# A change to a kernel

A Trainium2 kernel in raw Bass for eight cores. Each change is traced through the code before it is run; then its result is given, and at the end why.

## The inputs

From the reference program:

~~~python
D_MODEL = 1024
BATCH = 1
SEQ = 512
DEPTH = 1
N_META = 16
N_HEADS = 16
N_KV_HEADS = 4
HEAD_DIM = 64
Q_GROUP = N_HEADS // N_KV_HEADS
WINDOW = 128
BLOCK = 128
SSM_WIDTH = D_MODEL // 2
SSM_GROUP_CH = 16
SSM_GROUPS = SSM_WIDTH // SSM_GROUP_CH
SSM_STATE = 64
N_DIR = 2
DT_MIN = 1e-3
DT_MAX = 1e-1
D_FF = 2816
EPS = 1e-6
NEG = -1e30
ATTN_Q = N_HEADS * HEAD_DIM
ATTN_KV = N_KV_HEADS * HEAD_DIM
SPLITS = [ATTN_Q, ATTN_Q + ATTN_KV, ATTN_Q + 2 * ATTN_KV,
          ATTN_Q + 2 * ATTN_KV + SSM_WIDTH,
          ATTN_Q + 2 * ATTN_KV + SSM_WIDTH + D_MODEL]
IN_COLS = ATTN_Q + 2 * ATTN_KV + SSM_WIDTH + 2 * D_MODEL
kernel_name = "hybrid_s5_swa_macaron_encoder"
~~~

The reference program's inputs, by name, type and shape, before any split over the cores:

~~~text
x: float32 [1, 512, 1024]
meta_tokens: float32 [16, 1024]
ffn1_norm: float32 [1, 1024]
ffn1_w_gate: float32 [1, 1024, 2816]
ffn1_w_up: float32 [1, 1024, 2816]
ffn1_w_down: float32 [1, 2816, 1024]
mix_norm: float32 [1, 1024]
w_in: float32 [1, 1024, 4096]
ssm_lam_re: float32 [1, 2, 32, 64]
ssm_lam_im: float32 [1, 2, 32, 64]
ssm_log_dt: float32 [1, 2, 32]
ssm_b_re: float32 [1, 2, 32, 64, 16]
ssm_b_im: float32 [1, 2, 32, 64, 16]
ssm_c_re: float32 [1, 2, 32, 16, 64]
ssm_c_im: float32 [1, 2, 32, 16, 64]
ssm_d: float32 [1, 512]
ssm_w_glu: float32 [1, 512, 512]
attn_sink: float32 [1, 16]
w_branch_ssm: float32 [1, 512, 1024]
w_branch_attn: float32 [1, 1024, 1024]
w_out: float32 [1, 1024, 1024]
ffn2_norm: float32 [1, 1024]
ffn2_w_gate: float32 [1, 1024, 2816]
ffn2_w_up: float32 [1, 1024, 2816]
ffn2_w_down: float32 [1, 2816, 1024]
final_norm: float32 [1024]
~~~

## The kernel

This version passes the check below. Parts that the changes do not touch are left out, as marked.

~~~python
import math
from contextlib import ExitStack
import numpy as np
import concourse.bass as bass
from concourse import mybir
F32 = mybir.dt.float32
F32R = mybir.dt.float32r
ALU = mybir.AluOpType
ACT = mybir.ActivationFunctionType
AX = mybir.AxisListType
CORES = 8
P = 128
D = 1024
KD = D // P
SEQ, META = 512, 16
T = META + SEQ
# ... lines 17 to 19 left out
REST = T - FULL * P
FF = 2816
KF = FF // P
FH = KF // 2
HALF = T // 2
EPS = 1e-6
HALVES = [slice(0, KD // 2), slice(KD // 2, KD)]
HEADS, KVH, DH, QG = 16, 4, 64, 4
WINDOW = 128
AHEAD = OWN + WINDOW
BLOCKS = (T - WINDOW - AHEAD) // OWN + 1
# ... lines 31 to 33 left out
GROUPS, STATE, CH = 32, 64, 16
SSM = GROUPS * CH
KS = SSM // P
GB = P // CH
CHUNK = 8
NCH = T // CHUNK
OCH = OWN // CHUNK
PCH = 72
COL_Q, COL_K, COL_V = 0, HEADS * DH, (HEADS + KVH) * DH
COL_U = (HEADS + 2 * KVH) * DH
COL_GS = COL_U + SSM
COL_GA = COL_GS + D
GELU_CUBIC = 0.044715
GELU_SCALE = GELU_CUBIC * 2.0 * math.sqrt(2.0 / math.pi)
# ... lines 48 to 58 stand in the diff
def c_down(half, m):
    return half * (FH + KD) + FH + m
C_U = 2 * (FH + KD)
C_K = C_U + 2
C_V = C_K + 1
C_Q = C_V + 1
C_GATE = C_Q + 4
C_GLU = C_GATE + 8
C_BA = C_GLU + 1
# ... lines 68 to 76 left out
ACC_BANK = [2, 3, 3, 3, 3, 3, 3, 1, 2, 3, 0, 1, 2] + [j % 2 for j in range(UP2)] + [2, 3]
TR_BANK = [4, 4, 3, 3, 3, 3, 5, 6, 7, 6, 7, 4, 5] + [4 + j % 2 for j in range(UP2)] + [6, 7]
BLOCK_END = ([C_Q + 2 * n + 1 for n in range(6)] + [C_GLU, C_BA + 1, C_BA + 3, C_BS, C_BS + 1, C_OUT + 2, C_OUT + 3]
             + [C_UP2 + 2 * j + 1 for j in range(UP2)] + [C_END - 1] * 2)
# ... lines 81 to 86 stand in the diff
S_HI = S_ADDED + ADDED
S_X = S_HI + 2
S_MORE = S_X + 1
S_SCAN = S_MORE + 2
# ... lines 91 to 97 stand in the diff
    free = {n: OPENED.get(n, n - SLOTS) for n in range(N_SLOTS)}
    for c in range(C_END):
        n = min(range(SLOTS if c < C_Q else N_SLOTS), key=lambda n: free[n])
        assert free[n] < c
        slot.append(n)
        before.append(last.get(n, OPENED[n] if n in (S_HI, S_HI + 1, S_X) else None))
# ... lines 104 to 106 left out
DIST_AFTER = BEFORE.index(C_V)
# ... lines 108 to 112 left out
class Chain:
    def __init__(self, eng, sem):
        self.eng, self.sem, self.n = eng, sem, 0
    def __call__(self, ins):
        self.n += 1
        ins.then_inc(self.sem, 1)
        self.eng.wait_ge(self.sem, self.n)
def after(eng, sem, n):
    if n > 0:
        eng.wait_ge(sem, n)
def build(nc, tokens, key_distance, ssm_mask, ffn1_norm, ffn1_w_gate, ffn1_w_up, ffn1_w_down, mix_norm, w_in,
# ... lines 124 to 126 left out
    with ExitStack() as ctx:
        def sb(name, shape, dt=F32, stack=ctx):
            return stack.enter_context(nc.sbuf_tensor(name, shape, dt))
# ... lines 130 to 147 left out
        dist_area = over_x(T)
# ... lines 149 to 153 left out
        u_own = over_x(GROUPS, OCH)
        row_pick = over_x(4, OCH)
        group_pick = over_x(4)
        with ExitStack() as s0:
            ring = sb("ring", [P, SLOTS, CW], stack=s0)
        ring_lo = sb("ring_lo", [P, SLOTS, CW], F32R)
        with ExitStack() as s0:
            wh = sb("wh", [P, 2, CW], F32R, s0)
        wh_slot = sb("wh_slot", [P, 2, CW])
        ident = sb("ident", [P, P])
# ... lines 164 to 166 left out
        dskip = sb("dskip", [P, KS])
        own_group = sb("own_group", [P, GB, CH])
        rstd_b = sb("rstd_b", [P, T])
        rcol = sb("rcol", [P, FULL + 3])
        var = sb("var", [P, FULL + 1])
        expo = sb("expo", [P, 1])
        first_copy = sb("first_copy", [P, 1])
# ... lines 174 to 179 stand in the diff
        ssum, sq = sums[:, 0:T], sums[:, T:2 * T]
        phase = sums[:].rearrange("p (q g k) -> p q g k", q=2, g=GB)
        diag = sb("diag", [P, FULL + 1, P])
        rk = diag[0:1, 0, :]
        raw_row = diag[:].rearrange("p t n -> p (t n)")
# ... lines 185 to 220 stand in the diff
            sin_ = sb("sin_", [P, 2, 2, GB, NCH], stack=s2)
            tu = sb("tu", [P, 2, 2, GB, OCH], stack=s2)
            sx = sb("sx", [P, 2, 2, GB, OCH], stack=s2)
            kT = sb("kT", [P, 2, T], stack=s2)
            vt = sb("vt", [P, KTILES, KVH * DH], stack=s2)
            mx = sb("mx", [P, TILES], stack=s2)
            negm = sb("negm", [P, TILES], stack=s2)
            sk = sb("sk", [P, TILES], stack=s2)
# ... lines 229 to 238 stand in the diff
            sig = sb("sig", [P, KS, OWN], stack=s2)
            ysf = sb("ysf", [P, KS, OWN], stack=s2)
            mg = sb("mg", [P, 2, 2, KD // 2, OWN], stack=s2)
            sqo = sb("sqo", [P, KD, OWN], stack=s2)
            yas = sb("yas", [P, KD, OWN], stack=s2)
            f1 = sb("f1", [P, 2, 4 * OWN], stack=s2)
            ssq_o = sb("ssq_o", [P, OWN], stack=s2)
# ... lines 246 to 256 stand in the diff
        toep_dram = nc.dram_tensor("toep_kept", [KS, CHUNK, CH, GB, P], F32, kind="Internal").ap()
        u_dram = nc.dram_tensor("u_regroup", [KS, GB, CH, CHUNK, NCH], F32, kind="Internal").ap()
        x_loaded = [sem("x_loaded0"), sem("x_loaded1")]
# ... lines 260 to 264 left out
        w_hi, w_lo, chunk_done = sem("w_hi"), sem("w_lo"), sem("chunk_done")
# ... lines 266 to 271 left out
        (ssm_in, ct_mm, ct_ev, bb_ready, w1t_ready, w1t_mm, w1_ev, phase_ready, kernels_ready, lag_mm, lag_ev,
         krow_mm, krow_ev, lag0_ready, w1_kept, cp_kept, phase_kept, toep_kept) = (sem(n) for n in (
            "ssm_in", "ct_mm", "ct_ev", "bb_ready", "w1t_ready", "w1t_mm", "w1_ev", "phase_ready", "kernels_ready",
            "lag_mm", "lag_ev", "krow_mm", "krow_ev", "lag0_ready", "w1_kept", "cp_kept", "phase_kept", "toep_kept"))
# ... lines 276 to 278 left out
        w1_in, cp_in, toep_in, phase_in = ([sem(f"{n}{par}") for par in (0, 1)] for n in (
            "w1_in", "cp_in", "toep_in", "phase_in"))
        decay_ready = sem("decay_ready")
        (sin_mm, sin_ev, sx_ready, u_own_ready, y_mm, y_rows, y_turned, y_ev, gelu_arg, gelu_exp, z_ready, picks_made
# ... lines 283 to 290 left out
        own = [{k: sem(f"own_{k}_{n}") for k in ("sq_ready", "ssq_mm", "var_ready", "rstd_ready", "xn_ready")}
# ... lines 292 to 295 left out
        F, B = slice(0, STATE), slice(STATE, P)
        def tile(t):
            return slice(t * P, min((t + 1) * P, T))
# ... lines 299 to 314 left out
        def key_pieces(row):
            blocks = row[..., AHEAD:AHEAD + BLOCKS * OWN].rearrange("p (b n) -> p b n", n=OWN)[:, :, 0:META]
            return row[..., 0:AHEAD], blocks, row[..., T - WINDOW:T]
        def of_keys(row):
            blocks = row[..., AHEAD:KEYS - WINDOW].rearrange("p (b n) -> p b n", n=META)
            return row[..., 0:AHEAD], blocks, row[..., KEYS - WINDOW:KEYS]
# ... lines 321 to 340 stand in the diff
            return ring_lo[:, SLOT[c]]
        def value_at(t):
            return (4 + t // 2, t % 2 * KVH * DH)
# ... lines 344 to 348 left out
        def _(sp):
            def weight_chunk(c, parts, first_half=None):
                if BEFORE[c] is not None:
                    sp.wait_ge(chunk_done, BEFORE[c] + 1)
                elif S_ADDED <= SLOT[c] < S_HI:
                    all_kept(sp)
                elif S_MORE <= SLOT[c] < S_SCAN:
                    sp.wait_ge(sin_mm, 2 * KS)
                elif S_SCAN <= SLOT[c] < S_KEYS:
                    sp.wait_ge(y_mm, KS)
                elif SLOT[c] == S_KEYS:
                    sp.wait_ge(pv_mm, TILES)
                if first_half is not None:
                    sp.dma_start(*first_half).then_inc(half_loaded, 16)
                for dst, src in parts:
                    sp.dma_start(dst, src).then_inc(w_loaded[SLOT[c]], LOAD // len(parts))
                if c == DIST_AFTER:
                    for b in (0, 1):
                        for dst, src in zip(of_keys(dist[b * OWN:(b + 1) * OWN, :]), key_pieces(key_distance)):
                            sp.dma_start(dst, src).then_inc(dist_in, 16)
            def cols_of(c, first, n, w, k0, nk, col):
                return (raw(c)[:, first:first + nk * n].rearrange("p (k n) -> p k n", k=nk),
                        kview(w)[:, k0:k0 + nk, col:col + n])
            for half in (0, 1):
                cols = slice(half * D // 2, (half + 1) * D // 2)
                sp.dma_start(x_nat[0:REST, FULL, cols], tokens[FULL * P:T, cols]).then_inc(x_loaded[half], 16)
                sp.dma_start(x_nat[:, 0:FULL, cols], tokens[0:FULL * P, cols].rearrange("(t p) n -> p t n", p=P)
                             ).then_inc(x_loaded[half], 16)
            for half in (0, 1):
                for f in range(half * FH, (half + 1) * FH):
                    c = c_up(f)
                    parts = [cols_of(c, 0, P, ffn1_w_gate[0], 0, KD, f * P),
                             cols_of(c, KD * P, P, ffn1_w_up[0], 0, KD, f * P)]
                    if c == 0:
                        weight_chunk(c, parts[1:], parts[0])
                    else:
                        weight_chunk(c, parts)
                for m in range(KD):
                    c = c_down(half, m)
# ... lines 388 to 402 stand in the diff
                    c = C_BA + 2 * n + a
                    weight_chunk(c, [cols_of(c, 0, 512, w_branch_attn[0], 4 * a, 4, n * 512)])
            for n in (0, 1):
                c = C_BS + n
                weight_chunk(c, [cols_of(c, 0, 512, w_branch_ssm[0], 0, KS, n * 512)])
            for k in (0, 1):
                for n in (0, 1):
                    c = C_OUT + 2 * k + n
                    weight_chunk(c, [cols_of(c, 0, 512, w_out[0], 4 * k, 4, n * 512)])
            for j in range(UP2 - 1):
                for k in (0, 1):
                    c = C_UP2 + 2 * j + k
                    weight_chunk(c, [cols_of(c, 0, 512, (ffn2_w_gate[0], ffn2_w_up[0])[j % 2], 4 * k, 4, j // 2 * 512)])
            for k in (0, 1):
                c = C_UP2 + 2 * (UP2 - 1) + k
                rows = raw(c).rearrange("p (k q n) -> p k q n", k=4, q=2)
                weight_chunk(c, [(rows[:, :, q, :], kview(w)[:, 4 * k:4 * k + 4, WIDE * 512:FF])
                                 for q, w in enumerate((ffn2_w_gate[0], ffn2_w_up[0]))])
            for j in range(KF // 2):
                c = C_DOWN2 + j
                if c < C_END - 1:
                    weight_chunk(c, [cols_of(c, 0, D, ffn2_w_down[0], 2 * j, 2, 0)])
                else:
                    weight_chunk(c, [cols_of(c, D, D, ffn2_w_down[0], 2 * j + 1, 1, 0)],
                                 cols_of(c, 0, D, ffn2_w_down[0], 2 * j, 1, 0))
            for h, part in enumerate(HALVES):
                sp.wait_ge(own[1]["xn_ready"], h + 1)
# ... lines 430 to 432 left out
        def _(pool):
# ... lines 434 to 460 left out
            step(pool.memset(ident[:], 0.0))
            step(pool.affine_select(out=ident[:], in_=ident[:], compare_op=ALU.not_equal, fill=1.0, base=0,
# ... lines 463 to 471 left out
            step(pool.affine_select(out=own_group[:], in_=own_group[:], compare_op=ALU.is_ge, fill=0.0, base=0,
                                    pattern=[[-CH, GB], [0, CH]], channel_multiplier=1))
            step(pool.affine_select(out=own_group[:], in_=own_group[:], compare_op=ALU.is_ge, fill=0.0, base=CH - 1,
                                    pattern=[[CH, GB], [0, CH]], channel_multiplier=-1))
# ... lines 476 to 480 left out
            pool.tensor_copy(lam_raw[:, 2], dt_raw.unsqueeze(2).to_broadcast([GROUPS, 2, STATE])
# ... lines 482 to 484 left out
                pool.tensor_tensor(rcol[:, 0:FULL + 1], var[:], expo[:].to_broadcast([P, FULL + 1]), ALU.pow
                                   ).then_inc(norms[n]["rcol_ready"], 1)
            def state_params(i):
# ... lines 488 to 499 stand in the diff
                pool.wait_ge(norms[0]["sum_ready"], k + 1)
                pool.tensor_tensor(ssum, ssum, t1[:, k % 2], ALU.add).then_inc(norms[0]["sum_ready"], 1)
            token_rstd(0)
# ... lines 503 to 521 left out
            ts(tn(M0), tn(A_), 0.35, ALU.is_le)
            ts(tn(M1), tn(A_), -0.35, ALU.is_ge)
            tt(tn(M0), tn(M0), tn(M1), ALU.mult)
            ts(tn(M1), tn(M0), -1.0, ALU.mult, 1.0, ALU.add)
# ... lines 526 to 534 left out
            tt(tn(LBR), tn(ER), tn(COS), ALU.mult)
            tt(tn(LBI), tn(ER), tn(SINR), ALU.mult)
            tt(tn(X_), tn(E1), tn(COS), ALU.mult)
            tt(tn(X_), tn(X_), tn(COSM1), ALU.add)
            tt(tn(DEN), tn(LR), tn(LR), ALU.mult)
            tt(tn(M0), tn(LI), tn(LI), ALU.mult)
            tt(tn(DEN), tn(DEN), tn(M0), ALU.add)
            tt(tn(CR), tn(X_), tn(LR), ALU.mult)
            tt(tn(M0), tn(LBI), tn(LI), ALU.mult)
            tt(tn(CR), tn(CR), tn(M0), ALU.add)
            tt(tn(CI), tn(LBI), tn(LR), ALU.mult)
            tt(tn(M0), tn(X_), tn(LI), ALU.mult)
            tt(tn(CI), tn(CI), tn(M0), ALU.subtract)
            tt(tn(R8), tn(ER), tn(ER), ALU.mult)
            tt(tn(R8), tn(R8), tn(R8), ALU.mult)
            tt(tn(R8), tn(R8), tn(R8), ALU.mult)
            powers(PW, tn(LBR), tn(LBI))
            u1, u2, tmp2 = [tn(COS), tn(SINR)], [tn(X_), tn(U2I)], [tn(M0), tn(M1)]
# ... lines 553 to 556 left out
            powers(UA, tn(UB + 8), tn(UB + 17))
            pool.sem_inc(powers_ready, 1)
            for i in range(KS):
                if i + 1 < KS:
                    pool.wait_ge(ct_mm, i + 1)
# ... lines 562 to 577 stand in the diff
                after(pool, sx_ready, i - 1)
                step(pool.tensor_copy(decay[:, par],
                                      prm[:, R8, i * GB:(i + 1) * GB].unsqueeze(2).to_broadcast([P, GB, NCH])))
# ... lines 581 to 611 stand in the diff
            spread_decay(3)
            output_kernels_in(2)
            output_kernels_in(3)
            for s in own:
# ... lines 616 to 618 left out
        def _(pe):
            def chunk_ready(c):
                if c < C_Q:
# ... lines 622 to 625 left out
            def half_of(k):
                return slice(k % 2 * OWN, (k % 2 + 1) * OWN)
            def stand(bank, c, t0, nk, x_hi, x_lo, ready=None, from_k=0, beside=None):
                for k in range(nk):
                    if ready is not None:
                        pe.wait_ge(ready, from_k + k + 1)
                    cols = slice((t0 + k) * P, (t0 + k + 1) * P)
                    for n, (w, xt) in enumerate(((hi(c), x_hi), (hi(c), x_lo), (left(c), x_hi))):
                        for a in (0, 1):
                            ins = pe.matmul(PS[:, bank + a, 0:HALF], w[:, cols],
# ... lines 636 to 654 left out
            def sum_squares(n):
                s = norms[n]
                pe.wait_ge(s["sum_ready"], KD + 1)
                for t in range(FULL + 1):
                    cols = tile(t)
# ... lines 660 to 669 left out
            def ssm_evacuated(c):
                for i, stage in ssm_slots(c):
                    if stage == 0:
                        pe.wait_ge(ct_ev, i + 1)
                    if stage == 4:
                        pe.wait_ge(w1_ev, 2 * i + 2)
# ... lines 676 to 699 left out
            def ssm_lags(c, h):
                banks = ssm_banks(c)
                for i, stage in ssm_slots(c):
                    if stage != 6:
                        continue
                    if h == 0:
                        pe.wait_ge(kernels_ready, i + 1)
# ... lines 707 to 716 left out
            def up_chunk(f):
# ... lines 718 to 758 left out
                stand(4 * b + 2, c, KD, KD, xh, xl, beside=beside).then_inc(chunk_done, 1)
            def down_chunk(half, m):
# ... lines 761 to 775 left out
                stand(down_bank(half, m), c, 0, FH, gh, gl, gl_ready if m == 0 else None, half * FH, beside
                      ).then_inc(chunk_done, 1)
# ... lines 778 to 797 left out
            for j in (0, 1):
                c = C_U + j
                chunk_ready(c)
                for t in (0, 1):
# ... lines 802 to 805 left out
                    stand(2 * bt, c, t * KD, KD, xh, xl, norms[1]["xl_ready"] if bt == 0 else None
                          ).then_inc(chunk_done if t else u_mm, 1)
# ... lines 808 to 813 left out
            for a in (0, 1):
                pe.wait_ge(u_ready, a + 1)
                stand(2 * a, C_K, a * KD, KD, xh, xl).then_inc(chunk_done if a else k_mm, 1)
            nv = KVH * DH
            def value_tile(t):
                bank, o = value_at(t)
                back = slice(T - WINDOW, T)
                of_hi, of_lo = ((xh[:, :, 0:P], xl[:, :, 0:P]), xk, (xh[:, :, back], xl[:, :, back]))[t]
                for k in range(KD):
                    for n, (xt, w) in enumerate(((of_hi, hi(C_V)), (of_hi, left(C_V)), (of_lo, hi(C_V)))):
# ... lines 824 to 830 left out
            def own_chunk(n, k):
                c = C_Q + 2 * n + k
                chunk_ready(c)
                if k == 0:
                    if n == 1:
                        pe.wait_ge(v_ready, 1)
                    if n == 2:
                        pe.wait_ge(ev_ready, B_Q + 2)
                    after(pe, gates_ev, n - 2)
# ... lines 840 to 857 stand in the diff
                    four = slice(4 * h, 4 * h + 4)
                    q = 2 * par + h
# ... lines 860 to 866 stand in the diff
            def turn_y(n):
                pe.wait_ge(y_rows, n + 1)
                for t in range(CHUNK):
                    for h in (0, 1):
                        o = PS[h * OWN:(h + 1) * OWN, 5, n * P:(n + 1) * P].rearrange("p (r t k) -> p r t k", r=2, t=CHUNK)
                        ins = pe.matmul(o[:, :, t, :], y_row[:, n, t * 4 * CH:(t + 1) * 4 * CH], row_pick[:, h::2, :],
                                        start=True, stop=True)
                ins.then_inc(y_turned, 1)
            def scores(t):
                a, b, rp = t // 4, t // 2 % 2, t % 2
                part = slice(b * DH, (b + 1) * DH)
                if t == 0:
                    pe.wait_ge(sin_ev, 6 * KS)
                after(pe, biased, t - 3)
# ... lines 881 to 884 left out
            def turn_probs(t):
                pe.wait_ge(p_ready, t + 1)
                after(pe, pt_act, t)
                for j in range(KTILES):
                    ins = pe.transpose(PS[:, 2, tile(j)], sc[:, t % 3, tile(j)], ident[:])
                ins.then_inc(t_mm, 1)
            def values(t):
# ... lines 892 to 894 left out
                for j in range(KTILES):
                    for r in (0, 1):
                        own = slice(r * OWN, (r + 1) * OWN)
# ... lines 898 to 900 left out
            pe.wait_ge(u_ready, KS)
# ... lines 902 to 910 left out
            ins.then_inc(chunk_done, 1)
# ... lines 912 to 940 left out
            for t in range(TILES):
# ... lines 942 to 951 left out
                if t == TILES - 2:
# ... lines 953 to 955 left out
                    stream(ACC_BANK[B_GLU], C_GLU, lambda j: z[:, j * OWN:(j + 1) * OWN], KS, True, True
                           ).then_inc(chunk_done, 1)
# ... lines 958 to 962 left out
            for n in (0, 1):
                b = B_BA + n
                for a in (0, 1):
                    c = C_BA + 2 * n + a
                    chunk_ready(c)
                    stream(ACC_BANK[b], c, lambda j: yas[:, a * QG + j, :], QG, a == 0, a == 1).then_inc(chunk_done, 1)
# ... lines 969 to 971 left out
            for n in (0, 1):
                b = B_BS + n
                chunk_ready(C_BS + n)
                stream(ACC_BANK[b], C_BS + n, lambda j: ysf[:, j, :], KS, True, True).then_inc(chunk_done, 1)
# ... lines 976 to 978 left out
            for k in (0, 1):
                pe.wait_ge(mg_ready, k + 1)
                for n in (0, 1):
                    c = C_OUT + 2 * k + n
                    chunk_ready(c)
                    stream(ACC_BANK[B_OUT + n], c, lambda j: mg[:, k, 0, j, :], 4, k == 0, k == 1,
                           B_OUT if k == 1 and n == 1 else None).then_inc(chunk_done, 1)
# ... lines 986 to 988 left out
            def up_sum_squares():
                pe.wait_ge(own[0]["sq_ready"], 1)
                for a in (0, 1):
                    ins = pe.matmul(PS[a * OWN:(a + 1) * OWN, 5, 0:1], ssq_o[:], ones[:, 0:1], start=True, stop=True)
                ins.then_inc(own[0]["ssq_mm"], 1)
# ... lines 994 to 999 left out
            for j in range(UP2):
                b = B_UP2 + j
                for k in (0, 1):
# ... lines 1003 to 1006 left out
                    if j == 0:
                        pe.wait_ge(own[0]["xn_ready"], k + 1)
                    stream(ACC_BANK[b], c, lambda i: xn[:, 4 * k + i, :], 4, k == 0, k == 1).then_inc(chunk_done, 1)
# ... lines 1010 to 1017 left out
            for j in range(KF // 2 - 1):
# ... lines 1019 to 1023 left out
                ins.then_inc(chunk_done, 1)
# ... lines 1025 to 1033 left out
            down_part(last, 1, 1).then_inc(chunk_done, 1)
            for n in (0, 1):
                turn(B_DOWN2 + n)
            for h, part in enumerate(HALVES):
                pe.wait_ge(own[1]["sq_ready"], h + 1)
                for k in range(part.start, part.stop):
                    ins = pe.matmul(PS[0:OWN, 5, 0:1], sqo[:, k, :], ones[:, 0:1], start=k == 0, stop=k == KD - 1)
            ins.then_inc(own[1]["ssq_mm"], 1)
            pe.wait_ge(own[1]["rstd_ready"], 1)
# ... lines 1043 to 1045 left out
        def _(act):
# ... lines 1047 to 1052 left out
            def evacuate(b):
                if b == B_DOWN2:
                    act.wait_ge(down2_half, 1)
                else:
                    act.wait_ge(chunk_done, BLOCK_END[b] + 1)
                after(act, tr_mm, b - 1)
# ... lines 1059 to 1071 left out
            def rstd_out(n):
                act.wait_ge(norms[n]["bcast_mm"], 1)
                act.activation(rstd_b[:, 0:FULL * P], PS[:, 6, :], ACT.Copy)
                act.activation(rstd_b[:, FULL * P:T], PS[:, 7, 0:REST], ACT.Copy).then_inc(norms[n]["rstd_ready"], 1)
            def ssm_kernels(c, stages):
                banks = ssm_banks(c)
                for i, stage in ssm_slots(c):
                    if stage not in stages:
                        continue
                    if stage == 0:
                        act.wait_ge(ct_mm, i + 1)
                        after(act, lag_mm, i)
                        act.activation(cT[:].rearrange("p a n -> p (a n)"), PS[:, banks[1], 0:2 * P], ACT.Copy
# ... lines 1085 to 1103 stand in the diff
            def late_constants():
                with nc.allow_non_contiguous_dma("gains and parameters, a few KB"):
                    for n, g in enumerate((mix_norm[0], ffn2_norm[0], final_norm)):
                        act.dma_start(gains[:, n + 1, :], g.rearrange("(k p) -> p k", p=P)).then_inc(const_loaded, 16)
                    act.wait_ge(consts_made, 1)
                    act.dma_start(dskip[:], ssm_d[0].rearrange("(b p) -> p b", p=P)).then_inc(const_loaded, 16)
# ... lines 1110 to 1114 left out
            def up_step(f):
# ... lines 1116 to 1118 left out
                if f == 0:
                    act.wait_ge(lam_tr, 1)
                    act.activation(prm[:, LR:LI + 1].rearrange("p q g -> p (q g)"), PS[:, 5, 0:2 * GROUPS], ACT.Copy)
                    act.activation(tn(DT), PS[:, 5, 2 * GROUPS:3 * GROUPS], ACT.Exp).then_inc(act_small_done, 1)
# ... lines 1123 to 1130 left out
                if f == FH:
                    act.wait_ge(chunk_done, c_down(0, KD - 1) + 1)
# ... lines 1133 to 1148 left out
            for k in range(KD):
# ... lines 1150 to 1155 left out
                if k == 6:
                    act.wait_ge(w_loaded[SLOT[0]], LOAD)
                    act.activation(hi(0)[:, KD * P:CW], raw(0)[:, KD * P:CW], ACT.Copy).then_inc(w_hi, 1)
            for k in (KD - 2, KD - 1):
                norm_square(0, k)
            for half in (0, 1):
                for f in range(half * FH, (half + 1) * FH):
                    up_step(f)
                    if f == 1:
# ... lines 1165 to 1168 left out
                        act.activation(tn(SINR), tn(R_), ACT.Sin).then_inc(act_small_done, 1)
# ... lines 1170 to 1175 left out
            def regroup_in(later):
                gs = slice(GB, GROUPS) if later else slice(0, GB)
                act.wait_ge(u_out[later], 16 * (KS - 1) if later else 16)
                for s in range(CHUNK):
                    act.dma_start(U[s * CH:(s + 1) * CH, gs, :],
                                  u_dram.rearrange("b g c s k -> s c (b g) k")[s][:, gs, :]).then_inc(u_in[later], 16)
# ... lines 1182 to 1192 left out
            def state_inputs(i):
                after(act, sx_ready, i - 1)
                for ri, bank in ((0, 6), (1, 0)):
                    act.wait_ge(sin_mm, 2 * i + ri + 1)
# ... lines 1197 to 1200 left out
                    act.activation(dst(F, slice(0, NCH - OCH)), src(F)[:, :, :, OCH:NCH], ACT.Copy).then_inc(sin_ev, 1)
                    act.activation(dst(F, slice(NCH - OCH, NCH)), src(F)[:, :, :, 0:OCH], ACT.Copy).then_inc(sin_ev, 1)
                    act.activation(dst(B, slice(None, None, -1)), src(B), ACT.Copy).then_inc(sin_ev, 1)
# ... lines 1204 to 1224 left out
            def values_out():
                act.wait_ge(rk_mm, 1)
                act.wait_ge(chunk_done, C_V + 1)
# ... lines 1228 to 1252 left out
            act.activation(y1[:], PS[:, 5, 0:KS * OWN], ACT.Copy).then_inc(y_ev, 1)
            act.activation(arg[:], PS[:, 5, 0:KS * OWN], ACT.Square).then_inc(y_ev, 1)
# ... lines 1255 to 1272 left out
            act.activation(sig[:].rearrange("p b n -> p (b n)"), PS[:, 5, KS * OWN:2 * KS * OWN], ACT.Sigmoid).then_inc(glu_sig, 1)
# ... lines 1274 to 1284 left out
        def _(ve):
            link = Chain(ve, dve_chain)
# ... lines 1287 to 1322 left out
            def token_diag(n):
                s = norms[n]
                ve.wait_ge(s["rcol_ready"], 1)
                for t in range(FULL):
                    ve.tensor_scalar(diag[:, t, :], ident[:], rcol[:, t:t + 1], None, ALU.mult)
                ve.tensor_scalar(diag[0:REST, FULL, 0:REST], ident[0:REST, 0:REST], rcol[0:REST, FULL:FULL + 1], None,
                                 ALU.mult).then_inc(s["diag_ready"], 1)
            big = [P, GB // 2, CHUNK, CH]
            def table(k):
                return [prm[:, k + 9 * q:k + 9 * q + 9] for q in (0, 1)]
            def ssm_setup():
# ... lines 1334 to 1336 left out
                link(ve.reciprocal(prm[:, DEN], prm[:, DEN]))
                tt(prm[:, CR], prm[:, CR], prm[:, DEN], ALU.mult)
                tt(prm[:, CI], prm[:, CI], prm[:, DEN], ALU.mult)
                pw = table(PW)
                for q in (0, 1):
                    for dst, part, order in ((cpw, F, slice(1, 9)), (cpw, B, slice(8, 0, -1)),
                                             (bpw, F, slice(7, None, -1)), (bpw, B, slice(0, 8))):
                        ins = ve.tensor_copy(dst[part, q].rearrange("p g i -> p i g"), pw[q][part, order])
                link(ins)
# ... lines 1346 to 1352 stand in the diff
                cmul([bb[:, 0], bb[:, 1]], coef, [b_raw[:, 0], b_raw[:, 1]],
                     [tmp[:, q, 0:P].rearrange("p (g c) -> p g c", g=GB) for q in (0, 1)])
                link(ve.tensor_scalar(bb[:, 2], bb[:, 1], -1.0, None, ALU.mult))
                for dr, part in enumerate((B, F)):
                    for ri in (0, 1):
                        ins = ve.tensor_copy(bb_apart[part, ri, :, dr, :], bb[part, 2 * ri])
# ... lines 1359 to 1373 stand in the diff
                cmul([phase[:, q].rearrange("p g (j l) -> p g j l", l=8) for q in (0, 1)],
                     [ua[q][:, :, gs].rearrange("p j g -> p g j").unsqueeze(3).to_broadcast(es) for q in (0, 1)],
                     [ub[q][:, 0:8, gs].rearrange("p l g -> p g l").unsqueeze(2).to_broadcast(es) for q in (0, 1)],
                     [tmp[:, q].rearrange("p (g j l) -> p g j l", g=GB, l=8) for q in (0, 1)])
                for q in (0, 1):
                    ins = ve.tensor_tensor(phase[:, q, :, 0:NCH], phase[:, q, :, 0:NCH],
# ... lines 1380 to 1386 stand in the diff
                cmul([kern[:, 0, halves[h]], kern[:, 1, halves[h]]],
                     [bpw[:, q, groups(i, h)].unsqueeze(3).to_broadcast(big) for q in (0, 1)],
                     [bb[:, q, halves[h]].unsqueeze(2).to_broadcast(big) for q in (0, 1)], t4)
                if h == 1:
                    ve.sem_inc(w1t_ready, 1)
            def output_kernels(i, h):
# ... lines 1393 to 1395 left out
                cmul([kern[:, 0, halves[h]], kern[:, 1, halves[h]]],
                     [cpw[:, q, groups(i, h)].unsqueeze(3).to_broadcast(big) for q in (0, 1)],
                     [cT[:, q].rearrange("p (g c) -> p g c", g=GB)[:, halves[h]].unsqueeze(2).to_broadcast(big)
                      for q in (0, 1)], t4)
                if h == 1:
                    ve.sem_inc(kernels_ready, 1)
# ... lines 1402 to 1417 left out
            def up_step(f):
# ... lines 1419 to 1433 left out
                ve.wait_ge(chunk_done, c + 1)
# ... lines 1435 to 1443 left out
            def down_step(half, m):
# ... lines 1445 to 1447 left out
                ve.wait_ge(chunk_done, c + 1)
# ... lines 1449 to 1478 left out
            for half in (0, 1):
                for f in range(half * FH, (half + 1) * FH):
                    up_step(f)
                if half == 1:
                    ve.wait_ge(phase_kept, 16 * KS)
# ... lines 1484 to 1502 left out
            ve.wait_ge(chunk_done, C_U + 1)
# ... lines 1504 to 1514 left out
            ve.wait_ge(chunk_done, C_U + 2)
# ... lines 1516 to 1520 left out
            for a in (0, 1):
                if a:
                    ve.wait_ge(chunk_done, C_K + 1)
# ... lines 1524 to 1527 left out
            def scan(i):
                par = i % 2
                ve.wait_ge(sin_ev, 6 * (i + 1))
                ve.wait_ge(phase_in[par], 16 * (i // 2 + 1))
# ... lines 1532 to 1549 left out
            for i in range(KS):
                scan(i)
                if i == 0:
                    ve.wait_ge(chunk_done, C_V + 1)
# ... lines 1554 to 1606 left out
            def own_var(n, tokens_in):
                ve.wait_ge(own[n]["ssq_mm"], 1)
                ve.tensor_scalar(var_o[0:tokens_in], PS[0:tokens_in, 5, 0:1], 1.0 / D, EPS, ALU.mult, ALU.add
                                 ).then_inc(own[n]["var_ready"], 1)
            for h, part in enumerate(HALVES):
# ... lines 1612 to 1614 left out
                own_gained(0, part).then_inc(own[0]["xn_ready"], 1)
            link(ve.tensor_tensor(sqo[:], h_own[:], h_own[:], ALU.mult))
            ve.tensor_reduce(ssq_o[:], sqo[:].rearrange("p k n -> p n k"), AX.X, ALU.add).then_inc(own[0]["sq_ready"], 1)
# ... lines 1618 to 1625 left out
            def evacuate(j):
                b = B_UP2 + j
                ve.wait_ge(chunk_done, BLOCK_END[b] + 1)
                ve.wait_ge(tr_mm, b - 1)
                ve.wait_ge(own[0]["rstd_ready"], 1)
# ... lines 1631 to 1636 left out
            for h, part in enumerate(HALVES):
# ... lines 1638 to 1641 left out
                ve.tensor_tensor(sqo[:, part], h_own[:, part], h_own[:, part], ALU.mult).then_inc(own[1]["sq_ready"], 1)
# ... lines 1643 to 1646 left out
            for part in HALVES:
                ve.tensor_tensor(xn[:, part], xn[:, part], PS[:, 4, 0:OWN].unsqueeze(1).to_broadcast([P, KD // 2, OWN]),
                                 ALU.mult).then_inc(own[1]["xn_ready"], 1)
# ... lines 1650 to 1665 left out
def kernel(**inputs):
# ... lines 1667 to 1679 left out
    args = [nc.dram_tensor(name, a.shape, _mybir.dt.from_np(a.dtype), kind="ExternalInput").ap()
            for name, a in maps[0].items()]
    args.append(nc.dram_tensor("out_own", (KD, P, OWN), F32, kind="ExternalOutput").ap())
# ... lines 1683 to 1686 left out
~~~

## The check

Each version is built for the chip and then run in the instruction-level simulator with its race detector on. The run must end, and the outputs must be finite and agree with the reference within bounds. A version can fail by a data race, a semaphore race, a deadlock, NaN or inf, wrong values, a read of memory that it has not written, or a refusal by the build. The simulator fills memory that was never written with NaN and refuses most reads of bytes that still belong to an earlier tile. The race detector takes semaphore waits and drains, with what follows from them, as order. Queue order serves between TensorE's matmuls and transposes, except in the row-tile case below; on another engine it does not order a compute instruction's write after an earlier compute instruction's read, whatever the distance. It also counts as data races, when nothing orders them, two engines on one PSUM bank and 32-partition quadrant, reads included; two matmuls from different row tiles of one tiling mode into one bank and quadrant; and two Pool instructions in which different Q7 cores both read or both write the same 16 partitions, the cores being counted from each operand's start partition. A wait on an engine's compute instruction covers its earlier compute instructions. Most reads of SBUF or PSUM bytes last written under another tensor's name are refused, padding included.

## Change 1, to the kernel above

~~~diff
--- before.py
+++ after.py
@@ -48,11 +48,11 @@
 EXP_RANGE = 87.0
 CW = 2048
 LOAD = 32
-SLOTS, ADDED, MORE = 4, 2, 6
+SLOTS, ADDED, MORE = 4, 3, 6
 TILES = HEADS // 2
 PW, UB, UA = 0, 18, 36
 LR, LI, DT, A_, TH, NR, R_, RH, AC, E1, EXPA, SINH, COSM1, ER = range(UA, UA + 14)
-CR, CI, R8, LBR, LBI, X_, DEN, COS, SINR, M0, M1, U2I = range(UA + 18, UA + 30)
+CR, CI, LBR, LBI, X_, DEN, COS, SINR, M0, M1, U2I, R8 = range(UA + 18, UA + 30)
 PRM_ROWS = 66
 def c_up(f):
     return (f // FH) * (FH + KD) + f % FH
@@ -81,6 +81,7 @@
 Y_BANK = [5, 2]
 TR_COL = [0, 256, 0, 0, 0, 0, 256, 256, 256, 0, 0, 0, 0] + [0] * UP2 + [0, 0]
 SSM_AT, SSM_STAGES = 6, 7
+MADE = [*range(1, KS), 0]
 def ssm_slots(c):
     return [(i, c - SSM_AT - SSM_STAGES * i) for i in range(KS) if 0 <= c - SSM_AT - SSM_STAGES * i <= SSM_STAGES]
 S_ADDED = SLOTS
@@ -91,7 +92,7 @@
 S_KEYS = S_MORE + MORE + 1
 N_SLOTS = S_KEYS + 1
 OPENED = {S_HI: C_K, S_HI + 1: C_V, S_X: C_V, S_KEYS: C_GLU,
-          **{n: C_U - 1 for n in range(S_ADDED, S_HI)}, **{n: C_Q + 7 for n in range(S_MORE, S_SCAN)},
+          **{n: C_U - 4 for n in range(S_ADDED, S_HI)}, **{n: C_Q + 7 for n in range(S_MORE, S_SCAN)},
           **{n: C_Q + 9 for n in range(S_SCAN, S_KEYS)}}
 def slots():
     slot, before, last = [], [], {}
@@ -174,6 +175,7 @@
         negslope = sb("negslope", [P, TILES])
         negsink = sb("negsink", [P, TILES])
         prm = sb("prm", [P, PRM_ROWS, GROUPS])
+        prm_slot = prm[:, 0:2 * GROUPS].rearrange("p r g -> p (r g)")
         mask = sb("mask", [P, NCH])
         h_own = sb("h_own", [P, KD, OWN])
         sums = sb("sums", [P, 2 * GB * PCH])
@@ -185,36 +187,40 @@
         c_raw = raw_row[:, 0:2 * P].rearrange("p (q n) -> p q n", q=2)
         b_raw = raw_row[:, 2 * P:4 * P].rearrange("p (q g c) -> p q g c", q=2, g=GB)
         PS = ctx.enter_context(nc.psum_tensor("PS", [P, 8, 512], F32))
+        made = ExitStack()
+        w1 = sb("w1", [P, 2, GB, P], stack=made)
+        kern = sb("kern", [P, 2, GB, CHUNK, CH], stack=made)
         with ExitStack() as s1:
             hT = sb("hT", [P, KD, T], stack=s1)
             gh = sb("gh", [P, FH, T], F32R, s1)
             gl = sb("gl", [P, FH, T], F32R, s1)
             t1 = sb("t1", [P, 2, T], stack=s1)
             t2 = sb("t2", [P, 2, T], stack=s1)
-            kern = sb("kern", [P, 2, GB, CHUNK, CH], stack=s1)
-            w1 = sb("w1", [P, 2, GB, P], stack=s1)
             bb = sb("bb", [P, 3, GB, CH], stack=s1)
             bb_apart = sb("bb_apart", [P, 2, GB, 2, CH], stack=s1)
             cT = sb("cT", [P, 2, P], stack=s1)
             cpw = sb("cpw", [P, 2, GROUPS, CHUNK], stack=s1)
             bpw = sb("bpw", [P, 2, GROUPS, CHUNK], stack=s1)
             tmp = sb("tmp", [P, 2, GB * PCH], stack=s1)
+            lag_row = sb("lag_row", [P, 3 * P + 15 * CH], stack=s1)
         with ExitStack() as s1:
-            sb("hT_again", [P, KD, T], stack=s1)
+            sb("to_gh", [P, KD * T], stack=s1)
             x_nat = sb("x_nat", [P, FULL + 1, D], stack=s1)
         w1_row = w1[:].rearrange("p q g n -> p (q g n)")
-        lags, lag0, krow = w1_row[:, 0:2 * P], w1_row[:, 2 * P:3 * P], w1_row[:, 3 * P:3 * P + 15 * CH]
+        lags, lag0, krow = lag_row[:, 0:2 * P], lag_row[:, 2 * P:3 * P], lag_row[:, 3 * P:3 * P + 15 * CH]
         kern_row = kern[:].rearrange("p q g s c -> p (q g s c)")
         lam_raw = kern_row[0:GROUPS, 0:3 * P].rearrange("g (q d p) -> g q d p", q=3, d=2)
         dt_raw = kern_row[0:GROUPS, 3 * P:3 * P + 2]
         power_tmp = [kern_row[:, (4 + q) * P:(5 + q) * P] for q in (0, 1)]
         with ExitStack() as s2:
+            w1b = [w1[:]]
+            cpb = [kern[:].rearrange("p q g s c -> p q g (s c)")]
             scan_tmp = sb("scan_tmp", [P, 4, GB, NCH], stack=s2)
             ta, tb = scan_tmp[:, 0:2], scan_tmp[:, 2:4]
             uT = scan_tmp[:].rearrange("p q g k -> p (q g k)").rearrange("p (b s k) -> p b s k", b=KS, s=CHUNK)
             U = sb("U", [P, GROUPS, NCH], stack=s2)
-            w1b = sb("w1b", [P, 2, 2, GB, P], stack=s2)
-            cpb = sb("cpb", [P, 2, 2, GB, P], stack=s2)
+            w1b.append(sb("w1b", [P, 2, GB, P], stack=s2)[:])
+            cpb.append(sb("cpb", [P, 2, GB, P], stack=s2)[:])
             toep = sb("toep", [P, 2, GB, P], stack=s2)
             eb = sb("eb", [P, 2, 2, GB, PCH], stack=s2)
             decay = sb("decay", [P, 2, GB, NCH], stack=s2)
@@ -229,10 +235,12 @@
             rs = sb("rs", [P, TILES], stack=s2)
             den = sb("den", [P, TILES], stack=s2)
         with ExitStack() as s2:
-            sb("to_toep", [P, 4 * GB * NCH + GROUPS * NCH + 8 * GB * P], stack=s2)
+            sb("to_sin", [P, 8 * GB * NCH + 6 * GB * P + 4 * GB * PCH + 2 * GB * NCH], stack=s2)
             xk = [sb(f"xk_{n}", [P, KD, P], F32R, s2) for n in ("hi", "lo")]
         xo = sums[:, 0:KD * OWN].rearrange("p (k n) -> p k n", k=KD)
+        made.close()
         with ExitStack() as s2:
+            more_in = sb("more_in", [P, 2, CW], stack=s2)
             y1 = sb("y1", [P, KS * OWN], stack=s2)
             arg = sb("arg", [P, KS * OWN], stack=s2)
             z = sb("z", [P, KS * OWN], stack=s2)
@@ -246,11 +254,11 @@
             var_o = sb("var_o", [P, 1], stack=s2)
             rstd_o = sb("rstd_o", [P, 1], stack=s2)
             sb("to_w1b", [P, 2 * GROUPS * NCH - 3920], stack=s2)
-            more = sb("more", [P, MORE + 1, CW], stack=s2)
+            more = sb("more", [P, MORE - 1, CW], stack=s2)
             ggs = sb("ggs", [P, KF, OWN], stack=s2)
             sb("to_kT", [P, 480], stack=s2)
             keys_slot = sb("keys_slot", [P, CW], stack=s2)
-            added = sb("added", [P, ADDED, CW], stack=s2)
+            added = sb("added", [P, ADDED - 1, CW], stack=s2)
         w1_dram = nc.dram_tensor("w1_kept", [KS, P, 2 * GB * P], F32, kind="Internal").ap()
         cp_dram = nc.dram_tensor("cp_kept", [KS, P, 2 * GB * P], F32, kind="Internal").ap()
         phase_dram = nc.dram_tensor("phase_kept", [KS, P, 2 * GB * PCH], F32, kind="Internal").ap()
@@ -321,20 +329,22 @@
         def words(c):
             return FH * P if c < C_U and c % (FH + KD) >= FH else CW
         def all_kept(eng):
-            for s in (w1_kept, cp_kept, phase_kept):
-                eng.wait_ge(s, 16 * KS)
+            for s, n in ((w1_kept, KS - 1), (cp_kept, KS - 1), (phase_kept, KS)):
+                eng.wait_ge(s, 16 * n)
             eng.wait_ge(toep_kept, 16 * CHUNK * KS)
         def raw(c):
             n = SLOT[c]
             if n < S_ADDED:
                 return ring[:, n]
             if n < S_HI:
-                return added[:, n - S_ADDED]
+                return added[:, n - S_ADDED] if n < S_HI - 1 else prm_slot
             if n < S_X:
                 return wh_slot[:, n - S_HI]
             if n < S_MORE:
                 return x_slot[:]
-            return more[:, n - S_MORE] if n < S_KEYS else keys_slot[:]
+            if n == S_KEYS:
+                return keys_slot[:]
+            return more_in[:, (n - S_MORE) // 2] if n in (S_MORE, S_SCAN) else more[:, n - S_MORE - (1 if n < S_SCAN else 2)]
         def hi(c):
             return wh[:, c % 2]
         def left(c):
@@ -388,15 +398,20 @@
                     weight_chunk(c, [cols_of(c, 0, P, ffn1_w_down[0], half * FH, 6, m * P),
                                      cols_of(c, 6 * P, P, ffn1_w_down[0], half * FH + 6, FH - 6, m * P)])
             win = w_in[0]
+            def own_weights(c):
+                n, k = (c - C_Q) // 2, (c - C_Q) % 2
+                weight_chunk(c, [cols_of(c, 0, 512, win, 4 * k, 4, (COL_Q, COL_Q + 512, COL_GS, COL_GS + 512, COL_GA,
+                                                                   COL_GA + 512)[n])])
             for j in (0, 1):
                 c = C_U + j
                 weight_chunk(c, [cols_of(c, t * KD * P, P, win, 0, KD, COL_U + (2 * j + t) * P) for t in (0, 1)])
+                if j == 0:
+                    for c in range(C_Q, C_Q + ADDED):
+                        own_weights(c)
             weight_chunk(C_K, [cols_of(C_K, a * KD * P, P, win, 0, KD, COL_K + a * P) for a in (0, 1)])
             weight_chunk(C_V, [cols_of(C_V, 0, KVH * DH, win, 0, KD, COL_V)])
-            for n, cols in enumerate((COL_Q, COL_Q + 512, COL_GS, COL_GS + 512, COL_GA, COL_GA + 512)):
-                for k in (0, 1):
-                    c = C_Q + 2 * n + k
-                    weight_chunk(c, [cols_of(c, 0, 512, win, 4 * k, 4, cols)])
+            for c in range(C_Q + ADDED, C_GLU):
+                own_weights(c)
             weight_chunk(C_GLU, [cols_of(C_GLU, 0, SSM, ssm_w_glu[0], 0, KS, 0)])
             for n in (0, 1):
                 for a in (0, 1):
@@ -488,12 +503,12 @@
                 for ri, c_par in enumerate((ssm_c_re, ssm_c_im)):
                     for dr in (0, 1):
                         pool.dma_start(c_raw[:, ri, dr * STATE:(dr + 1) * STATE],
-                                       c_par[0, dr].rearrange("g c p -> (g c) p")[i * P:(i + 1) * P, :]
+                                       c_par[0, dr].rearrange("g c p -> (g c) p")[MADE[i] * P:(MADE[i] + 1) * P, :]
                                        ).then_inc(ssm_in, 16)
                 for ri, b_par in enumerate((ssm_b_re, ssm_b_im)):
                     for dr in (0, 1):
                         pool.dma_start(b_raw[dr * STATE:(dr + 1) * STATE, ri],
-                                       b_par[0, dr].rearrange("g p c -> p g c")[:, i * GB:(i + 1) * GB, :]
+                                       b_par[0, dr].rearrange("g p c -> p g c")[:, MADE[i] * GB:(MADE[i] + 1) * GB, :]
                                        ).then_inc(ssm_in, 16)
             for k in range(KD):
                 pool.wait_ge(norms[0]["sq_ready"], k + 1)
@@ -562,16 +577,17 @@
                     pool.wait_ge(bb_ready, i + 1)
                     state_params(i + 1)
                 pool.wait_ge(phase_ready, i + 1)
-                pool.dma_start(phase_dram[i], sums[:]).then_inc(phase_kept, 16)
-                pool.wait_ge(w1_ev, 2 * i + 2)
-                pool.dma_start(w1_dram[i], w1_row).then_inc(w1_kept, 16)
-                pool.wait_ge(kernels_ready, i + 1)
-                pool.dma_start(cp_dram[i], kern_row).then_inc(cp_kept, 16)
+                pool.dma_start(phase_dram[MADE[i]], sums[:]).then_inc(phase_kept, 16)
+                if i < KS - 1:
+                    pool.wait_ge(w1_ev, 2 * i + 2)
+                    pool.dma_start(w1_dram[MADE[i]], w1_row).then_inc(w1_kept, 16)
+                    pool.wait_ge(kernels_ready, i + 1)
+                    pool.dma_start(cp_dram[MADE[i]], kern_row).then_inc(cp_kept, 16)
                 pool.wait_ge(krow_ev, 2 * i + 2)
                 pool.wait_ge(lag0_ready, i + 1)
                 for s in range(CHUNK):
                     c0 = (CHUNK - 1 - s) * CH
-                    pool.dma_start(toep_dram[i, s].rearrange("c g n -> g c n"), krow[:, c0:c0 + P]
+                    pool.dma_start(toep_dram[MADE[i], s].rearrange("c g n -> g c n"), krow[:, c0:c0 + P]
                                    ).then_inc(toep_kept, 16)
             def spread_decay(i):
                 par = i % 2
@@ -581,31 +597,31 @@
                 pool.memset(decay[:, par, :, 0:1], 0.0).then_inc(decay_ready, 1)
             def input_kernel_in(i):
                 after(pool, sin_mm, 2 * i - 2)
-                pool.dma_start(w1b[:, i % 2].rearrange("p q g n -> p (q g n)"), w1_dram[i]).then_inc(w1_in[i % 2], 16)
+                pool.dma_start(w1b[i % 2].rearrange("p q g n -> p (q g n)"), w1_dram[i]).then_inc(w1_in[i % 2], 16)
             def phases_in(i):
                 after(pool, sx_ready, i - 1)
                 pool.dma_start(eb[:, i % 2].rearrange("p q g k -> p (q g k)"), phase_dram[i]).then_inc(phase_in[i % 2], 16)
             def output_kernels_in(i):
                 after(pool, y_mm, i - 1)
-                pool.dma_start(cpb[:, i % 2].rearrange("p q g n -> p (q g n)"), cp_dram[i]).then_inc(cp_in[i % 2], 16)
+                if i:
+                    pool.dma_start(cpb[i % 2].rearrange("p q g n -> p (q g n)"), cp_dram[i]).then_inc(cp_in[i % 2], 16)
                 pool.dma_start(toep[:, i % 2], toep_dram[i].rearrange("s c g n -> (s c) g n")).then_inc(toep_in[i % 2], 16)
             token_rstd(1)
             pool.wait_ge(chunk_done, C_U)
             all_kept(pool)
+            phases_in(0)
+            input_kernel_in(1)
+            output_kernels_in(0)
+            phases_in(1)
+            output_kernels_in(1)
             spread_decay(0)
             spread_decay(1)
-            input_kernel_in(0)
-            phases_in(0)
+            pool.wait_ge(chunk_done, C_V + 1)
             for s in u_in:
                 pool.wait_ge(s, 16 * CHUNK)
-            input_kernel_in(1)
-            phases_in(1)
-            pool.wait_ge(chunk_done, C_V + 1)
-            output_kernels_in(0)
+            pool.tensor_copy(u_own, U[:, :, 0:OCH]).then_inc(u_own_ready, 1)
             input_kernel_in(2)
-            output_kernels_in(1)
             input_kernel_in(3)
-            pool.tensor_copy(u_own, U[:, :, 0:OCH]).then_inc(u_own_ready, 1)
             phases_in(2)
             spread_decay(2)
             phases_in(3)
@@ -840,18 +856,18 @@
                 stream(ACC_BANK[B_Q + n], c, lambda j: xo[:, 4 * k + j, :], 4, k == 0, k == 1).then_inc(chunk_done, 1)
             def ssm_input(i):
                 par = i % 2
-                pe.wait_ge(w1_in[par], 16 * (i // 2 + 1))
+                after(pe, w1_in[par], 16 * ((i + 1) // 2))
                 pe.wait_ge(u_in[min(i, 1)], 16 * CHUNK)
                 after(pe, sin_ev, 6 * i)
                 for ri, bank in ((0, 6), (1, 0)):
                     for g in range(GB):
                         ins = pe.matmul(PS[:, bank + g // 4, (g % 4) * NCH:(g % 4 + 1) * NCH],
-                                        w1b[:, par, ri, g, :], U[:, i * GB + g, :], start=True, stop=True)
+                                        w1b[par][:, ri, g, :], U[:, i * GB + g, :], start=True, stop=True)
                     ins.then_inc(sin_mm, 1)
             def ssm_output(i):
                 par = i % 2
                 pe.wait_ge(sx_ready, i + 1)
-                pe.wait_ge(cp_in[par], 16 * (i // 2 + 1))
+                after(pe, cp_in[par], 16 * ((i + 1) // 2))
                 pe.wait_ge(toep_in[par], 16 * (i // 2 + 1))
                 pe.wait_ge(u_own_ready, 1)
                 for h in (0, 1):
@@ -860,7 +876,7 @@
                     o = PS[q * 32:(q + 1) * 32, Y_BANK[i // 2], :]
                     for ri in (0, 1):
                         pe.matmul(o, sx[:, par, ri, four, :].rearrange("p g k -> p (g k)"),
-                                  cpb[:, par, ri, four, :].rearrange("p g n -> p (g n)"), start=ri == 0, stop=False)
+                                  cpb[par][:, ri, four, :].rearrange("p g n -> p (g n)"), start=ri == 0, stop=False)
                     ins = pe.matmul(o, u_own[:, i * GB + 4 * h:i * GB + 4 * h + 4, :].rearrange("p g k -> p (g k)"),
                                     toep[:, par, four, :].rearrange("p g n -> p (g n)"), start=False, stop=True)
                 ins.then_inc(y_mm, 1)
@@ -1085,19 +1101,20 @@
                                        ).then_inc(ct_ev, 1)
                     if stage == 4:
                         act.wait_ge(w1t_mm, i + 1)
-                        after(act, toep_kept, 16 * CHUNK * i)
+                        after(act, w1_kept, 16 * i)
                         for ri in (0, 1):
                             act.activation(w1[:, ri].rearrange("p (a g) n -> p a (g n)", a=2),
                                            PS[:, banks[2 * ri]:banks[2 * ri] + 2, :], ACT.Copy).then_inc(w1_ev, 1)
                     if stage == 6:
                         act.wait_ge(lag_mm, i + 1)
-                        act.wait_ge(w1_kept, 16 * (i + 1))
+                        after(act, lag0_ready, i)
                         act.activation(lags.rearrange("p (d g c) -> p d g c", d=2, g=GB),
                                        PS[:, banks[0], 0:2 * P].rearrange("p (g d c) -> p d g c", g=GB, d=2), ACT.Copy
                                        ).then_inc(lag_ev, 1)
                         act.activation(lag0, PS[:, banks[1], 0:P], ACT.Copy).then_inc(lag_ev, 1)
                     if stage == 7:
                         act.wait_ge(krow_mm, i + 1)
+                        after(act, toep_kept, 16 * CHUNK * i)
                         for dst, src in ((0, CH), (8 * CH, 9 * CH)):
                             act.activation(krow[:, dst:dst + 7 * CH], PS[:, banks[0], src:src + 7 * CH], ACT.Copy
                                            ).then_inc(krow_ev, 1)
@@ -1346,7 +1363,7 @@
             halves = [slice(h * GB // 2, (h + 1) * GB // 2) for h in (0, 1)]
             t4 = [tmp[:, q, 0:GB * P // 2].rearrange("p (g s c) -> p g s c", g=GB // 2, s=CHUNK) for q in (0, 1)]
             def b_bar(i):
-                gs = slice(i * GB, (i + 1) * GB)
+                gs = slice(MADE[i] * GB, (MADE[i] + 1) * GB)
                 ve.wait_ge(ssm_in, i * 128 + 128)
                 after(ve, lag_mm, i)
                 coef = [prm[:, k, gs].unsqueeze(2).to_broadcast([P, GB, CH]) for k in (CR, CI)]
@@ -1359,15 +1376,16 @@
                 ins.then_inc(bb_ready, 1)
             def own_lag0(i):
                 ve.wait_ge(lag_ev, 2 * i + 2)
+                after(ve, toep_kept, 16 * CHUNK * i)
                 own = tmp[:, 0, 0:P]
                 tt(own, lag0, own_group[:].rearrange("p g c -> p (g c)"), ALU.mult)
-                link(ve.scalar_tensor_tensor(out=own, in0=ident[:], scalar=dskip[:, i:i + 1], in1=own, op0=ALU.mult,
+                link(ve.scalar_tensor_tensor(out=own, in0=ident[:], scalar=dskip[:, MADE[i]:MADE[i] + 1], in1=own, op0=ALU.mult,
                                              op1=ALU.add))
                 ve.tensor_reduce(krow[:, 7 * CH:8 * CH], own.rearrange("p (g c) -> p c g", g=GB), AX.X, ALU.add
                                  ).then_inc(lag0_ready, 1)
                 ve.wait_ge(lag0_ready, i + 1)
             def phases(i):
-                gs = slice(i * GB, (i + 1) * GB)
+                gs = slice(MADE[i] * GB, (MADE[i] + 1) * GB)
                 after(ve, phase_kept, 16 * i)
                 es = [P, GB, PCH // 8, 8]
                 ua, ub = table(UA), table(UB)
@@ -1380,7 +1398,7 @@
                                            mask[:].unsqueeze(1).to_broadcast([P, GB, NCH]), ALU.mult)
                 ins.then_inc(phase_ready, 1)
             def groups(i, h):
-                return slice(i * GB + halves[h].start, i * GB + halves[h].stop)
+                return slice(MADE[i] * GB + halves[h].start, MADE[i] * GB + halves[h].stop)
             def input_kernels(i, h):
                 if h == 0:
                     after(ve, cp_kept, 16 * i)
~~~

### Trace

1. The diff in order. ADDED goes 2→3; R8 moves to the last prm row; MADE = [1,2,3,0]; OPENED of the added slots C_U-1→C_U-4; prm_slot is a view of prm. w1 and kern go to a stack `made` below s1; lag_row is new; w1b[0]=w1, cpb[0]=kern; xk moves; more_in is new, `more` and `added` shrink. all_kept counts and raw() change. SP issues C_Q.. after C_U. Pool stores by MADE[i], skips the last w1/cp store and reorders its loads. PE waits on w1_in/cp_in change. ACT stages 4, 6 and 7 and DVE own_lag0 get other waits.

2. Layout in words from the base. w1 is 0–2048 and kern 2048–4096. hT is 4096–8320, gh –14128, gl –19936, t1 –20992, t2 –22048, bb –22432, bb_apart –22944, cT –23200, cpw –23712, bpw –24224, tmp –25376, lag_row (384+240) –26000. Second layout: scan_tmp –6208, U –8320, w1b[1] –10368, cpb[1] –12416, toep –14464, eb –16768, decay –17824, sin_ –19936, tu –20192, sx –20448, kT –21504, vt –22272. Third: more_in 0–4096, y1 through to_w1b –8320, more (5×2048) –18560, ggs –19968, to_kT –20448, keys_slot –22496, added –26592. The old end was also 26592, so space does not grow.

3. Does `added` reach live FFN1 data, now that it loads before FFN1 ends? It covers 22496–26592: bb_apart, cT, cpw, bpw, tmp, lag_row. None is gh, gl or hT. all_kept requires toep_kept 16·8·4, which follows krow_ev 8 and lag0_ready 4, the last SSM work. The question closes there.

4. prm_slot is rows 0–63, 64·32 = 2048 words = CW. R8 = 36+29 = 65, inside PRM_ROWS 66; U2I is row 64. The late reader is spread_decay, on row 65. Readers of CR, CI, UA and UB (b_bar, phases) precede phase_ready and lag0_ready, so all_kept covers them. powers(UA) writes rows 36–53 and misses R8. The bytes stay under the name prm.

5. Slots: C_U=38, C_K=40, C_V=41, C_Q=42. Chunks 42, 43, 44 take slots 4, 5, 6 (free 34). BEFORE is None for them, so all_kept(sp) runs. Chunk 45 takes the slot of 38, and 46 and 47 follow. A chunk with BEFORE = C_V still comes (about 49), so DIST_AFTER exists and lies in the later range.

6. Can SP stall for ever in all_kept before issuing 39? The SSM stages end at c = 6+21+7 = 34, and SP has issued through 38. Stage 7 needs chunks up to 35 only, and Pool reaches the last toep store before token_rstd(1). No cycle. The counts match: w1_kept gets 3·16, cp_kept 3·16, phase_kept 4·16. Whether a left-out line still waits for 16*KS of w1_kept or cp_kept cannot be seen.

7. Making order. i=0..3 makes blocks 1,2,3,0. State loads, dskip, b_bar, phases, groups and all three stores use MADE. input_kernel_in(1,2,3) reads dram blocks stored at i=0,1,2; block 0 stays in w1 and kern. w1_dram[0] and cp_dram[0] are unwritten and unread, since output_kernels_in(0) loads only toep.

8. Is w1 intact for ssm_input(0)? ACT writes it at stage 4 of i=3 after w1_kept 48. lags, lag0 and krow now live in lag_row. PE waits w1_ev 8 in ssm_evacuated. For kern, output_kernels(3) ends with kernels_ready 4, awaited by PE in ssm_lags. The two waits removed from Pool at i=3 are thus held by PE, and Pool's later writes follow PE's sin_mm 2 and y_mm 1.

9. lag_row reuse. Stage 6 of i waits lag0_ready i (DVE read lag0); PE's read of lags is covered by ACT's earlier wait krow_mm i. Stage 7 waits toep_kept 128·i before writing krow. own_lag0 waits the same before krow[7CH:8CH]. The store reads columns up to 112+128 = 240, all written under lag_row. In input_kernels, cp_kept 16·i reaches 48 at i=3.

10. Semaphore values on PE. w1_in: i=0 none, i=1 16, i=2 16 on par 0 (its first load), i=3 32 on par 1. cp_in is the same. toep_in keeps 16,16,32,32 with four loads. phase_in is unchanged.

11. Early Pool loads: after chunk_done 38 and all_kept they write w1b[1], cpb[1], toep and eb over gh/gl, whose last matmul reads were chunk 37. The former C_V wait before toep existed because xk lay there. xk now starts at 4096+13728 = 17824, the start of sin_, and ends at 19872.

12. Then does ACT write sin_ while PE reads xk in value_tile(1)? state_inputs(0) waits sin_mm 1, attached to PE's ssm_input(0). If PE issues that after the value tiles, matmuls complete in order, as the Trainium skill's TensorE page states, and the write is ordered. The PE lines that place ssm_input(0) are left out. The U regroup goes through DRAM, with V as the natural filler; this stays the main open point.

13. tu, sx and kT now lie over t1/t2 instead of kern/w1. Previously Pool's decay (16768–17824) lay over t1/t2 (15840–17952) and was written after token_rstd(1), so t1/t2 are dead by then; DVE's K and scan writes come later, through rcol_ready.

14. more_in[0] (w1) serves S_MORE after sin_mm 8; more_in[1] (kern) serves S_SCAN after y_mm 4. S_MORE+1 is more[0] over w1b[1], sin_mm 8. The other four are more[1..4], over cpb[1], toep, eb, decay and sin_, after y_mm 4. Indices run 0–4.

15. u_own still follows C_V and u_in. No load that ssm_input(0), ssm_input(1) or V needs sits behind Pool's C_V wait, so no cycle forms. In the view, prm rows merge contiguously; w1 and kern are F32 like the old buffers.

16. Nothing printed fails. The riskiest new access is sin_ over xk, closed by `act.wait_ge(sin_mm, 2 * i + ri + 1)` provided PE runs ssm_input(0) after V. A data race there would be the first failure. The forecast is a pass.

Verdict before the run: it passes the check (chance of passing: 77 in 100).

### Result

The version passed the check. It also gave the right result on a Trainium2 chip.

## Why change 1 passed

A near version read memory that it had not written, or went out of bounds:

~~~text
RuntimeError: Attempt to read data for sbuf tensor w1b_0 (id: 48) accessed memory that's potentially conflicting with
  - w1 (line 130, 
~~~

From that version to this one (the hunks that bear on the fault; 3 others are left out):

~~~diff
--- before.py
+++ after.py
@@ -188,7 +188,8 @@
         b_raw = raw_row[:, 2 * P:4 * P].rearrange("p (q g c) -> p q g c", q=2, g=GB)
         PS = ctx.enter_context(nc.psum_tensor("PS", [P, 8, 512], F32))
+        made = ExitStack()
+        w1 = sb("w1", [P, 2, GB, P], stack=made)
+        kern = sb("kern", [P, 2, GB, CHUNK, CH], stack=made)
         with ExitStack() as s1:
-            w1 = sb("w1", [P, 2, GB, P], stack=s1)
-            kern = sb("kern", [P, 2, GB, CHUNK, CH], stack=s1)
             hT = sb("hT", [P, KD, T], stack=s1)
             gh = sb("gh", [P, FH, T], F32R, s1)
@@ -213,12 +214,12 @@
         power_tmp = [kern_row[:, (4 + q) * P:(5 + q) * P] for q in (0, 1)]
         with ExitStack() as s2:
-            w1b = [sb("w1b_0", [P, 2, GB, P], stack=s2)]
-            cpb = [sb("cpb_0", [P, 2, GB, P], stack=s2)]
+            w1b = [w1[:]]
+            cpb = [kern[:].rearrange("p q g s c -> p q g (s c)")]
             scan_tmp = sb("scan_tmp", [P, 4, GB, NCH], stack=s2)
             ta, tb = scan_tmp[:, 0:2], scan_tmp[:, 2:4]
             uT = scan_tmp[:].rearrange("p q g k -> p (q g k)").rearrange("p (b s k) -> p b s k", b=KS, s=CHUNK)
             U = sb("U", [P, GROUPS, NCH], stack=s2)
-            w1b.append(sb("w1b_1", [P, 2, GB, P], stack=s2))
-            cpb.append(sb("cpb_1", [P, 2, GB, P], stack=s2))
+            w1b.append(sb("w1b", [P, 2, GB, P], stack=s2)[:])
+            cpb.append(sb("cpb", [P, 2, GB, P], stack=s2)[:])
             toep = sb("toep", [P, 2, GB, P], stack=s2)
             eb = sb("eb", [P, 2, 2, GB, PCH], stack=s2)
@@ -235,7 +236,8 @@
             den = sb("den", [P, TILES], stack=s2)
         with ExitStack() as s2:
-            sb("to_sin", [P, 8 * GB * NCH + 10 * GB * P + 4 * GB * PCH + 2 * GB * NCH], stack=s2)
+            sb("to_sin", [P, 8 * GB * NCH + 6 * GB * P + 4 * GB * PCH + 2 * GB * NCH], stack=s2)
             xk = [sb(f"xk_{n}", [P, KD, P], F32R, s2) for n in ("hi", "lo")]
         xo = sums[:, 0:KD * OWN].rearrange("p (k n) -> p k n", k=KD)
+        made.close()
         with ExitStack() as s2:
             more_in = sb("more_in", [P, 2, CW], stack=s2)
~~~

The easiest place to break is block 0, whose w1 and cp kernels no longer go through DRAM. `if i < KS - 1` skips its w1 and cp stores. Pool issues `input_kernel_in` only for blocks 1, 2 and 3, and `if i:` skips the cp load of block 0. `ssm_input(0)` and `ssm_output(0)` must therefore read what ACT and DVE left in `w1` and `kern`. The check refuses most reads of bytes last written under another tensor's name. That is a rule of the checker, and the near version's message shows it.

There `w1` and `kern` closed with `s1`, and `w1b[0]` was a new tensor `w1b_0`. Both start at the same base with 2048 words, so the address and the data agreed but the name did not. The message refuses a read of `w1b_0` against `w1`; the reader is likely the first matmul of `ssm_input(0)`. Here `w1b = [w1[:]]` and `cpb = [kern[:]...]` are views of the written tensors. `made` stays open past both scan layouts and closes before `more_in`, so nothing else is allocated over them meanwhile.

Contents and order hold too. `MADE` ends in 0, so block 0 is made last. PE waits for `w1_ev` 8 and `kernels_ready` 4. The lag rows moved to `lag_row`, so they no longer overwrite `w1`.

The trace in hindsight. The forecast was right. Step 8 decided most of it: block 0 survives in `w1` and `kern`, with 2·3+2 = 8 and 3+1 = 4 awaited by PE. No step tested the name under which block 0 is read, the near version's fault; step 1 only records "w1b[0]=w1, cpb[0]=kern". Step 7 is false in "all three stores use MADE": there are four, to `phase_dram`, `w1_dram`, `cp_dram` and `toep_dram`, and all use it. Step 1 is false in "`more` and `added` shrink": `more` goes from 7 to 5 tiles, but `added` keeps 2, since ADDED was 2 and ADDED - 1 is now 2. The layout of step 2, the 13728 words of step 11 and the semaphore values of step 10 recount correctly. Step 12 rested on left-out PE lines and step 13 partly on unseen order; the clean run settles both for the race detector. It also settles step 6's doubt about another wait for the old store counts.

To carry over. When a change drops a store and reload and reads a buffer in place across a re-layout, check that the reader uses the tensor name that wrote the bytes, not merely the same address. Check too that no other tensor allocated over its bytes is written before the last read.
